# A change to a kernel

A Trainium2 kernel in raw Bass. Each change is traced through the code before it is run; then its result is given, and at the end why.

## The inputs

From the reference program:

~~~python
D_MODEL = 1024
BATCH = 1
SEQ = 256
DEPTH = 2
HEAD_DIM = 64
MOBA_HEADS = (D_MODEL // 2) // HEAD_DIM
MOBA_WIDTH = MOBA_HEADS * HEAD_DIM
DIFF_HEADS = (D_MODEL // 2) // (2 * HEAD_DIM)
DIFF_V_DIM = 2 * HEAD_DIM
DIFF_WIDTH = DIFF_HEADS * DIFF_V_DIM
MIX_WIDTH = MOBA_WIDTH + DIFF_WIDTH
IN_WIDTH = 3 * MOBA_WIDTH + 3 * DIFF_WIDTH
MOBA_BLOCK = 256
MOBA_TOPK = 3
MOBA_Q_CHUNK = 64
DENSE_Q_BLOCK = 128
ROPE_THETA = 500000.0
ROPE_DIM = HEAD_DIM // 4
D_FF = -(-(8 * D_MODEL) // (3 * 256)) * 256
N_MOD = 6
EPS = 1e-6
N_MEM = 256
D_MIX = D_MODEL
SB_HEADS = 8
SB_HEAD_DIM = (D_MIX // 2) // SB_HEADS
SB_WIDTH = SB_HEADS * SB_HEAD_DIM
SB_BLOCK = 128
RET_HEADS = 4
RET_HEAD_DIM = (D_MIX // 2) // RET_HEADS
RET_WIDTH = RET_HEADS * RET_HEAD_DIM
RET_CHUNK = 128
ROPE_BASE = 10000.0
IN_COLS = 3 * SB_WIDTH + 4 * RET_WIDTH
XA_HEADS = 4
XA_HEAD_DIM = D_MODEL // XA_HEADS
PEER_HEADS = 8
PEER_NKEYS = 128
PEER_N_EXPERTS = PEER_NKEYS * PEER_NKEYS
PEER_DQ = 256
def setup_inputs(seed=0):
    out = dict(first_inputs(seed))
    for name, value in second_inputs(seed + 1).items():
        if name != "x":
            out[name + "_2"] = value
    return out
def setup_inputs(seed=0):
    import zlib
    import numpy as np
    out = dict(_drawn_inputs(seed))
    spreads = {}
    factors = {'norm_mix': 3.203,
     'moba_q_norm': 5.181,
     'moba_k_norm': 5.237,
     'moba_out_norm': 3.075,
     'diff_q_norm': 4.977,
     'diff_k_norm': 4.772,
     'diff_subln': 3.96,
     'norm_ffn': 3.014,
     'mix_norm_2': 3.706,
     'sb_norm_2': 4.706,
     'ret_norm_2': 6.039,
     'xa_norm_2': 8.0,
     'mem_norm_2': 8.0,
     'peer_norm_2': 10.475,
     'final_norm_2': 31.993}
    for name, (base, spread) in spreads.items():
        noise = np.random.default_rng([zlib.crc32(name.encode()), seed]).standard_normal(out[name].shape)
        drawn = base * np.exp(spread * noise) if base else spread * noise
        out[name] = __import__('jax').numpy.asarray(drawn.astype(out[name].dtype))
    for name, factor in factors.items():
        out[name] = (out[name] * factor).astype(out[name].dtype)
    return out
~~~

## The kernel

This version passes the check below. Parts that the changes do not touch are left out, as marked.

~~~python
import math
from contextlib import ExitStack
import numpy as np
import concourse.bass as bass
from concourse import mybir
P = 128
F32 = mybir.dt.float32
F32R = mybir.dt.float32r
U32 = mybir.dt.uint32
BF16 = mybir.dt.bfloat16
F16 = mybir.dt.float16
I32 = mybir.dt.int32
# ... lines 13 to 16 left out
D = 1024
DEPTH = 2
FF = 2816
# ... lines 20 to 26 stand in the diff
C1 = 6.28125
C2 = 0.0019350051879882812
C3 = 2.0 * math.pi - C1 - C2
ROUND = 12582912.0
# ... lines 31 to 33 left out
    def mark(self, key):
        self.n += self.by
        if not self.known:
            self.value[key] = self.n
        return self.sem, self.by
    def at(self, key):
        return self.sem, self.value[key] if self.known else 1
    def has(self, key):
        return key in self.value
class Counting:
    def step(self, *a, **k):
# ... lines 45 to 51 stand in the diff
        self.both, self.hi, self.lo = x, v[:, :, 0], v[:, :, 1]
class Waits:
    def __init__(self, e):
        self.e, self.past = e, {}
    def wait_ge(self, sem, value):
        if self.past.get(sem, 0) < value:
            self.past[sem] = value
            self.e.wait_ge(sem, value)
class Banks:
# ... lines 61 to 64 left out
    def take(self, key, b):
# ... lines 66 to 68 left out
        before = self.held.get(b)
# ... lines 70 to 72 left out
    def pair(self, key):
        self.turn += self.turn % 2
        b = 4 + self.turn % 4
        self.turn += 2
        before = [self.held.get(b), self.held.get(b + 1)]
        self.held[b] = self.held[b + 1] = key
        self.where[key] = b
        return b, before
class Gates:
# ... lines 82 to 90 stand in the diff
    def wunits(name, l, n):
        return [("w", a[name][l, i]) for i in range(n)]
# ... lines 93 to 130 left out
def program(nc, a, out):
    ctx = ExitStack()
    signals = []
    def signal(name, by=1):
        s = Signal(ctx.enter_context(nc.semaphore(name)), by)
        signals.append(s)
        return s
    base = 16512
    arena = ctx.enter_context(nc.sbuf_tensor("arena", [P, (229344 - base) // 4], F32))
    def at(name, off, n, dt):
        return nc.alloc_sbuf_tensor_at(name, [P, n], dt, offset=base + off)
    RAW = at("raw", 0, NRAW * UN, F32)
    HI = at("whi", 24576, NSP * UN, F32R)
    LO = at("wlo", 40960, NSP * UN, F32R)
    HT = Halves(at("ht", 57344, 2 * UN, F32R)[:, :])
    OH = [[at(f"oh0{i}", 73728 + 4 * (29696 + 1024 * i), 2048, F16) for i in range(3)],
          [at("oh1a", 65536, 2048, F16), at("oh1b", 65536 + 4096, 2048, F16)]]
    AG = at("big", 73728, 32768, F32)
# ... lines 149 to 155 left out
    PS = ctx.enter_context(nc.psum_tensor("banks", [P, 4096], F32))
    bank = [PS[:, i * 512:(i + 1) * 512] for i in range(8)]
    banks = Banks()
    def psum(key):
        return bank[banks.where.get(key, 0)]
    def parts(key):
# ... lines 162 to 169 stand in the diff
        return HI[:, k % NSP * UN:(k % NSP + 1) * UN]
    def wlo(k):
        return LO[:, k % NSP * UN:(k % NSP + 1) * UN]
# ... lines 173 to 179 left out
    MODC = SM[:, 1168:1232]
# ... lines 181 to 190 left out
    MACC = {(0, 0): ag(6144, 2048), (0, 1): ag(6144, 2048), (0, 2): ag(4096, 1024), (0, 3): ag(27648, 1024),
# ... lines 192 to 204 left out
    ROPE = ag(10496, 512)
    PRQ, PRV, QKT, PR, PTR, OO = 13312, 17408, 19456, 23552, 25088, 26624
# ... lines 207 to 209 left out
    SBQ, SBK, RQ, RK, RT = 8960, 9984, 11008, 12032, 13056
    SBV, RV, SRG, RING, OO2, KT, VM = 15104, 16128, 17152, 18176, 21248, 23296, 25344
    QTX, PB, PTB = 8960, 13056, 14592
# ... lines 213 to 220 stand in the diff
    lead = [u for u, x in enumerate(units) if x[0] == "m" and x[2:4] == (0, 0)]
    side = [u for u, x in enumerate(units) if x[0] == "m" and x[2:4] in ((0, 3), (1, 0), (1, 1))]
    main = [u for u in range(len(units)) if u not in {*lead, *side}]
    slot = {u: (RAW[:, i % NRAW * UN:(i % NRAW + 1) * UN], i % NRAW, i // NRAW) for i, u in enumerate(main)}
# ... lines 225 to 236 left out
    first, n = {}, 0
    for name, count in stages:
        first[name] = n
        n += count
    total = n
# ... lines 242 to 247 left out
    before = {x: ends[y] for x, y in zip(chain[1:] + ["end"], chain)}
# ... lines 249 to 254 left out
    d_kout = signal("k_out", 16)
    d_kseam = signal("k_seam_out", 16)
    d_kvout = [signal(f"kv_out{l}", 16) for l in range(DEPTH)]
    d_kv, d_k2, d_keys = signal("kv_in", 16), signal("in_const2", 16), signal("in_keys", 16)
# ... lines 259 to 264 stand in the diff
        "act_hi", "act_took", "act_squared", "act_part_hi", "act_setup", "act_soft"))
    lo, took_v, part_lo, mac, v_set, normal, v_soft, roped_v, top, hot = (signal(x) for x in (
# ... lines 267 to 279 stand in the diff
    def normed(on, name, c):
        if name[0] in ("mix1", "ffn"):
            on.wait_ge(*part_lo.at((*name, c // 2)))
# ... lines 283 to 288 left out
    def added(on, stage, i):
        if stage[0] in ("mix1", "ffn"):
            on.wait_ge(*(p_add if i < 2 else normal).at((*stage, "x", i)))
        else:
            on.wait_ge(*took_v.at(("y", *stage, i)))
    def y_done(on, stage, i):
        on.wait_ge(*unit.at(ends[stage] if i == 3 else ("y", *stage, i)))
# ... lines 296 to 316 stand in the diff
            if took_a.has(held):
# ... lines 318 to 320 left out
        def clear(key, b=None):
# ... lines 322 to 336 left out
        def column_turns(l, part, gs, bs):
# ... lines 338 to 342 left out
            for g, b in zip(gs, bs):
                src = (MACC[l, 1][:, 1024:], MACC[l, 2])[g // 2] if part else MACC[l, 0][:, g // 2 * 1024:]
# ... lines 345 to 349 left out
        def gate_row(l, g, bs=(None, None), part=(0, 1)):
            on.wait_ge(*mac.at((l, 3, 3) if g else (l, 1, 7)))
            src = MACC[l, 3] if g else MACC[l, 1]
            for q in part:
                b = clear(("mg", l, g, q), bs[q])
                e.matmul(bank[b][:, :], ONES, src[:, q * 512:(q + 1) * 512], start=True, stop=True).then_inc(
                    *modsum.mark((l, "gate", g, q)))
        def take():
            k = used[0]
# ... lines 359 to 367 stand in the diff
                if q == 0:
# ... lines 369 to 402 stand in the diff
            m.then_inc(*unit.mark(k))
        def a_unit(key, M, ready, between=None, b=None, head=False, low=None):
# ... lines 405 to 409 left out
            for n, q in ((n, q) for q in range(8) for n in range(2)) if head else ((n, q) for n in range(2) for q in range(8)):
                if n == 0:
                    ready(q)
                e.matmul(o[n], h[:, q, c[n]], M.hi[:, q], start=n == 0 and q == 0, stop=False,
                         skip_group_check=True)
                m = e.matmul(o[n], h[:, q, c[n]], M.lo[:, q], start=False, stop=False,
                             skip_group_check=True)
                if (n, q) == (0, 7) and between is not None:
                    between()
# ... lines 419 to 425 stand in the diff
                                 skip_group_check=True)
            m.then_inc(*unit.mark(k))
            return k
        def b_unit(keys, M, half, ready, b=(None, None), between=None, middle=None):
# ... lines 430 to 434 left out
            for pair in range(2):
# ... lines 436 to 438 left out
                for t in range(2):
                    for q in (2 * pair, 2 * pair + 1):
                        o = slice(t * 128, (t + 1) * 128)
                        e.matmul(psum(keys[t])[:, :], M.hi[:, half * 4 + q, o], h[:, q, :], start=half == 0 and q == 0,
                                 stop=False, skip_group_check=True)
                        m = e.matmul(psum(keys[t])[:, :], M.lo[:, half * 4 + q, o], h[:, q, :], start=False, stop=False,
                                     skip_group_check=True)
# ... lines 446 to 452 stand in the diff
                    m = e.matmul(psum(keys[t])[:, :], M.hi[:, half * 4 + q, o], w[:, q, :], start=False,
                                 stop=half == 1 and q == 3, skip_group_check=True)
            m.then_inc(*unit.mark(k))
        def c_unit(stage, M, o, opens, closes, ready, between=None):
# ... lines 457 to 459 left out
            def high(i):
                if opens:
                    clear(("y", *stage, i), i)
                for q in range(2):
                    x = slice(i // 2 * 128, i // 2 * 128 + 128)
                    c = slice(i % 2 * 512, (i % 2 + 1) * 512)
                    e.matmul(bank[i][:, :], M.hi[:, o + q, x], h[:, q, c], start=opens and q == 0, stop=False,
                             skip_group_check=True)
                    m = e.matmul(bank[i][:, :], M.lo[:, o + q, x], h[:, q, c], start=False, stop=False,
                                 skip_group_check=True)
                if i == 3:
                    m.then_inc(*hi_read.mark(k))
            def low(i):
                for q in range(2):
                    x = slice(i // 2 * 128, i // 2 * 128 + 128)
                    m = e.matmul(bank[i][:, :], M.hi[:, o + q, x], w[:, q, i % 2 * 512:(i % 2 + 1) * 512], start=False,
                                 stop=closes and q == 1, skip_group_check=True)
                if i == 3:
                    m.then_inc(*unit.mark(k))
# ... lines 479 to 485 stand in the diff
                    high(i)
                    low(i)
# ... lines 488 to 494 stand in the diff
            b = clear((*name, q), b)
            for k in range(2):
                for t in range(2):
                    o = bank[b][:, k * 256 + t * 128:k * 256 + t * 128 + 128]
# ... lines 499 to 626 left out
        def project(name, stage, o, between=None):
# ... lines 628 to 828 left out
        def peer(l):
            name = ("peer", l)
            turn_rows(name, 1)
            def ready(q):
                normed(on, ("pn", l), q)
            def turn_normed(q):
                on.wait_ge(*took_a.at(("xn", l, 1)))
                turn(("pn", l), q, XN2, None, (q + 1) % 4)
            for i in range(9):
# ... lines 838 to 844 stand in the diff
                    on.wait_ge(*took_v.at(("pq", l, h)))
# ... lines 846 to 854 left out
            def gate(half, g):
# ... lines 856 to 859 left out
                on.wait_ge(*hot.at((l, half, g)))
# ... lines 861 to 863 left out
                m.then_inc(*gated.mark((l, half, g)))
            plan = Gates()
            for u in range(64):
                if u == GATES:
                    for t in range(2):
                        b = clear(("top", l, t), t)
                        on.wait_ge(*top.at((l, "final")))
# ... lines 871 to 888 stand in the diff
                    for g in plan.step(second_pace(v))[0]:
                        gate(1, g)
                if v == 31:
# ... lines 892 to 897 stand in the diff
            first_mixer(l)
            feed_forward(l)
        for l in range(DEPTH):
# ... lines 901 to 903 left out
    def scalar(e, on):
        at, used = [0], [0]
        def upto(k):
            while at[0] <= min(k, total - 1):
                j = at[0]
                at[0] += 1
                u = place_of[j]
# ... lines 911 to 917 stand in the diff
            used[0] += 1
            upto(k + 1)
            return k
        def squares(name, slot_, src, junk, ready, part=range(4)):
            ss = ST[:, 16 * slot_:16 * slot_ + 4]
            for i in part:
# ... lines 924 to 926 left out
                e.activation(junk[:, (i % 2) * 512:(i % 2 + 1) * 512], src[:, i * 512:(i + 1) * 512], ACT.Square,
                             scale=1.0 / 32, accum_out=ss[:, i:i + 1]).then_inc(*squared.mark((*name, i)))
        def turn_scaled(key, scale, M, free):
            on.wait_ge(*turned.at(key))
            free()
            for k in range(2):
# ... lines 933 to 943 stand in the diff
                if q % 2:
# ... lines 945 to 957 left out
        def copy(dst, key, ready):
            ready()
            e.copy(dst, psum(key)[:, :]).then_inc(*took_a.mark(key))
# ... lines 961 to 964 left out
        def softmax(key, spans, scales, dst, st):
            on.wait_ge(*v_soft.at((*key, "nb")))
            for i, (c0, c1) in enumerate(spans):
                nb, sm = ST[:, st + 3 * i + 1:st + 3 * i + 2], ST[:, st + 3 * i + 2:st + 3 * i + 3]
                e.activation(dst[:, c0:c1], psum(key)[:, c0:c1], ACT.Exp, bias=nb, scale=scales[i],
                             accum_out=sm).then_inc(*took_a.mark(key))
# ... lines 971 to 1270 left out
        def peer(l):
# ... lines 1272 to 1279 left out
            def rows_normed():
                on.wait_ge(*inv.at(name))
                on.wait_ge(*squared.at((*name, 3)))
                for t in range(2):
                    e.activation(XN2[:, t * 1024:(t + 1) * 1024], XA[:, t * 1024:(t + 1) * 1024], ACT.Copy,
                                 scale=RMS[:, t:t + 1]).then_inc(*took_a.mark(("xn", l, t)))
            def exponent():
                g = ag(II, 768).rearrange("p (t w k) -> p t w k", t=2, w=3)[:, :, 2]
                on.wait_ge(*top.at((l, "soft")))
                e.activation(g, g, ACT.Exp).then_inc(*a_soft.mark(("gate", l)))
            for i in range(9):
# ... lines 1291 to 1295 left out
                for q in {2: (0, 1, 2), 3: (3,)}.get(i, ()):
                    turn_scaled(("pn", l, q), gcols(l, 4), HT, lambda: on.wait_ge(*unit.at(last_h[0])))
                since()
                if i < 8:
# ... lines 1300 to 1306 stand in the diff
                    since()
                    for t in range(2):
                        e.activation(ag(SC + (i - 1) * 512 + t * 256, 256), psum(key)[:, t * 256:(t + 1) * 256], ACT.Copy,
# ... lines 1310 to 1323 stand in the diff
                if u == GATES - 1:
# ... lines 1325 to 1329 left out
                if u == 63:
                    mm1 = k
                    split_weights(0)
# ... lines 1333 to 1344 stand in the diff
        squares(("m", 0), 1, MEM, ag(10240, 1024), lambda i: on.wait_ge(*d_mem[i // 2].at(0)))
# ... lines 1346 to 1359 left out
    def vector(e, on):
        at, used = [0], [0]
        def upto(k):
            through(place_of[k] + 1 if k < total else len(units))
        def through(n):
            while at[0] < n:
                u = at[0]
# ... lines 1367 to 1372 stand in the diff
                    e.tensor_tensor(wlo(j), slot[u][0], whi(j).bitcast(F32), ALU.subtract).then_inc(*lo.mark(j))
# ... lines 1374 to 1444 left out
        def rest(key, scale, M):
            ps = psum(key)
            on.wait_ge(*took_a.at(key))
            for k in range(2):
                part = key if k else (*key, "even")
# ... lines 1450 to 1462 stand in the diff
                key = (*name, q)
# ... lines 1464 to 1544 left out
                def wide(c0, c1):
                    return table[:, :, c0:c1].unsqueeze(2).broadcast_to([P, 2, 8, c1 - c0])
# ... lines 1547 to 1717 left out
            def weights(h):
                key = ("ret", l, h)
                on.wait_ge(*scored.at(key))
                on.wait_ge(*p_mul.at(("r", l, 3)))
                on.wait_ge(*d_k2.at(l))
                e.tensor_tensor(ag(RT + h * 384, 384), psum(key)[:, 0:384], ag(DT + h * 384, 384), ALU.mult).then_inc(
                    *took_v.mark(key))
# ... lines 1725 to 1882 left out
            e.tensor_scalar(u1, bp, 4, None, ALU.logical_shift_right).then_inc(*top.mark((l, "row", h)))
# ... lines 1884 to 1917 left out
        def shares(l):
            for _ in slots_summed(l, 7):
                pass
            gv, _ = slot_gates()
            ss, ri = (ag(SS + 16 * i, 16).rearrange("p (t h) -> p t h", t=2) for i in range(2))
            on.wait_ge(*a_soft.at(("gate", l)))
            e.tensor_reduce(ss, gv, X, ALU.add).then_inc(*top.mark((l, "total")))
# ... lines 1925 to 1927 left out
            e.tensor_tensor(gv, gv, ri.unsqueeze(3).broadcast_to([P, 2, 8, 16]), ALU.mult).then_inc(
                *top.mark((l, "final")))
        def slots_turned(l, t):
# ... lines 1931 to 1933 left out
            row, col, gate = (ps[:, i * 128:(i + 1) * 128].unsqueeze(2).broadcast_to([P, 128, 2]) for i in range(3))
            n = slice(t * 128, (t + 1) * 128)
            e.tensor_scalar(GHI[:, n], gate, 1024.0, None, ALU.mult).then_inc(*top.mark((l, "g", t)))
            e.tensor_copy(TI[:, n], row).then_inc(*top.mark((l, "i", t)))
            e.tensor_copy(TJ[:, n], col).then_inc(*top.mark((l, "j", t)))
            on.wait_ge(*top.at((l, "g", t)))
            e.scalar_tensor_tensor(GLO[:, n], gate, 1024.0, GHI[:, n], ALU.mult, ALU.subtract).then_inc(
                *took_v.mark(key))
        def one_hot(l, half, g):
            n = len(OH[half])
            w = OH[half][g % n]
            A = w[:, 0:1024].rearrange("p (t i c) -> p t i c", t=8, c=2)
            B = w[:, 1024:2048].rearrange("p (h t j c) -> p h t j c", h=2, t=8, c=2)
# ... lines 1947 to 1952 stand in the diff
            if g >= n:
                on.wait_ge(*gated.at((l, half, g - n)))
            e.tensor_tensor(B[:, 1], count(IOTAH[:, half * 64:half * 64 + 64], 32), of(TJ, 32), ALU.is_equal).then_inc(
                *hot.mark((l, half, g, "j")))
            e.tensor_tensor(A, count(IOTAH[:, :], 64), of(TI, 64), ALU.is_equal).then_inc(*hot.mark((l, half, g, "i")))
            on.wait_ge(*hot.at((l, half, g, "j")))
            e.tensor_tensor(B[:, 0], B[:, 1], of(GHI, 32), ALU.mult).then_inc(*hot.mark((l, half, g, "high")))
# ... lines 1960 to 1966 stand in the diff
            e.scalar_tensor_tensor(v, product, 1.0 / 1024, v, ALU.mult,
                                   ALU.mult).then_inc(*took_v.mark(key))
        def gate_step(l, half, due, new):
# ... lines 1970 to 1973 left out
        def peer(l):
# ... lines 1975 to 1980 left out
            def some(us):
                us += spent[0]
                while us > 0:
                    cost = next(steps, None)
                    if cost is None:
                        break
                    us -= cost
                spent[0] = min(us, 0.0)
            for i in range(9):
# ... lines 1990 to 1992 left out
                if i:
                    joined(ag(QT + (i - 1) * 512, 512), ("pq", l, i - 1))
                for q in {2: (0, 1, 2), 3: (3,)}.get(i, ()):
                    rest(("pn", l, q), gcols(l, 4), HT)
# ... lines 1997 to 2006 stand in the diff
                activated(u - 1)
                if u == GATES - 2:
                    some(1e9)
                    exponents(l)
                if u == GATES - 1:
                    shares(l)
# ... lines 2013 to 2025 stand in the diff
            for v in range(64):
                if v < 31:
                    gate_step(l, 1, *plan.step(second_pace(v)))
                if v == 31:
                    while plan.left():
# ... lines 2031 to 2036 stand in the diff
        def angles():
            w0, w1 = (ag(8928 + 32 * i, 32) for i in range(2))
            v0, v1 = (x.rearrange("p (t c f) -> p t c f", t=2, c=2) for x in (w0, w1))
            step = [0]
            def done():
                step[0] += 1
                return v_set.mark(("angle", step[0]))
            def wait():
                on.wait_ge(*v_set.at(("angle", step[0])))
            on.wait_ge(*d_pos.at(0))
            e.tensor_copy(POSF, POSI.bitcast(I32)).then_inc(*done())
            wait()
            on.wait_ge(*d_c1.at(0))
            for t in range(2):
                for c in range(2):
                    e.tensor_scalar(w0[:, t * 16 + c * 8:t * 16 + c * 8 + 8], INV, POSF[:, t:t + 1], None,
                                    ALU.mult).then_inc(*done())
            wait()
            e.tensor_scalar(v1[:, :, 0], v0[:, :, 0], 1.0 / (2 * math.pi), 0.25, ALU.mult, ALU.add).then_inc(*done())
# ... lines 2056 to 2134 left out
    def gpsimd(e, on):
# ... lines 2136 to 2163 left out
        def second_mixer(l):
# ... lines 2165 to 2184 left out
            for table in (sinc, cosc):
                e.tensor_tensor(pair(table), pair(table), ROWS, ALU.mult).then_inc(*p_mul.mark(("tables", l)))
            on.wait_ge(*p_mul.at(("tables", l)))
            for i in range(14):
# ... lines 2189 to 2196 left out
                if i in (7, 9):
# ... lines 2198 to 2205 stand in the diff
                    on.wait_ge(*top.at((l, "tif", h)))
                    for t in range(2):
# ... lines 2208 to 2213 stand in the diff
            first_mixer(l)
            feed_forward(l)
        for l in range(DEPTH):
# ... lines 2217 to 2220 left out
    def sync(e, on):
        at, used = [0], [0]
        def fetch(order, i, n):
            if i >= len(order):
                return
            u = order[i]
# ... lines 2227 to 2233 stand in the diff
        def upto(k):
            while at[0] < len(units) and (k >= total or at[0] <= place_of[k]):
# ... lines 2236 to 2239 left out
        def gate_bias(l, g):
            e.dma_start(GATE[g], a["bgate"][l, g].partition_broadcast(P)).then_inc(*d_gate[g].mark(l))
# ... lines 2242 to 2246 left out
        def halves(dst, src, done, key):
            for t in range(2):
                e.dma_start(dst[:, t * 1024:(t + 1) * 1024], src[t * P:(t + 1) * P, :]).then_inc(*done[t].mark(key))
# ... lines 2250 to 2349 left out
    for engine in (tensor, scalar, vector, gpsimd, sync):
# ... lines 2351 to 2379 left out
def lay_out(v):
    v = {k: np.asarray(x) for k, x in v.items()}
    L = DEPTH
    asc = np.ascontiguousarray
# ... lines 2384 to 2416 left out
    return {
# ... lines 2418 to 2427 left out
        "wq": a_form(v["xa_wq_2"]), "wo": c_form(v["xa_wo_2"]), "pwq": a_form(v["peer_wq_2"]),
# ... lines 2429 to 2434 stand in the diff
    from concourse.bass_utils import run_bass_kernel_spmd
# ... lines 2436 to 2443 left out
~~~

## The check

Each version is built for the chip and then run in the instruction-level simulator with its race detector on. The run must end, and the outputs must be finite and agree with the reference within bounds. A version can fail by a data race, a semaphore race, a deadlock, NaN or inf, wrong values, a read of memory that it has not written, or a refusal by the build. The simulator fills memory that was never written with NaN and refuses most reads of bytes that still belong to an earlier tile.

## Change 1, to the kernel above

~~~diff
--- before.py
+++ after.py
@@ -20,7 +20,13 @@
 EPS = 1e-6
 UN = 2048
 NRAW = 3
-GATES = 32
+GATES = 36
+FEW = 16
+NT = 256 - FEW
+SUB = P // FEW
+NG = NT // 8
+RINGS = 4
+POOLED = (37, 40, 43, 46, 49, 52, 55, 58)
 NSP = 2
 NEG = -1e30
 LOW = -3.0e38
@@ -45,7 +51,7 @@
         return self
     matmul = transpose = activation = copy = tensor_tensor = tensor_scalar = tensor_copy = memset = step
     scalar_tensor_tensor = tensor_reduce = reciprocal = max = max_index = match_replace = step
-    affine_select = dma_start = wait_ge = then_inc = step
+    affine_select = dma_start = indirect_dma_start = wait_ge = then_inc = step
 class Halves:
     def __init__(self, x):
         v = x.rearrange("p (c h n) -> p c h n", h=2, n=256)
@@ -82,9 +88,9 @@
     def __init__(self):
         self.n, self.made = 0, []
     def left(self):
-        return self.n < 32 or self.made
+        return self.n < NG or self.made
     def step(self, k):
-        done, self.made = self.made, list(range(self.n, min(32, self.n + k)))
+        done, self.made = self.made, list(range(self.n, min(NG, self.n + k)))
         self.n += len(self.made)
         return done, self.made
 def lists(a):
@@ -162,8 +168,10 @@
         b = banks.where.get(key, 0)
         v = PS[:, b * 512:(b + 2) * 512].rearrange("p (n h c) -> p n h c", n=2, h=2)
         return v[:, :, 0], v[:, :, 1]
-    def pair(x):
-        return x.rearrange("p (c n) -> p c n", n=256)
+    def pair(x, n=256):
+        return x.rearrange("p (c n) -> p c n", n=n)
+    def experts(j):
+        return ag(2 * NT * j, 2 * NT)
     def ag(o, n):
         return AG[:, o:o + n]
     def whi(k):
@@ -213,8 +221,12 @@
     QT, KY, SC = 13312, 17408, 19456
     TV, TIU, TIF, BV, BP, AF, BF = (23552 + 512 * i for i in range(7))
     E1, E2, RP, II, SS = 27136, 29184, 31232, 31744, 32512
+    HREP, ACC, ROWS_OF, PICK = 2048, 3072, 4096, 4096 + 1024 * RINGS
+    SLOTS, IDU, IDV, DOTS, IDF, IDC = (PICK + 128 + FEW * i for i in (0, 3, 4, 5, 6, 7))
+    DENSE = -(-(IDC + FEW) // (2 * NT)) - 1
     def gcols(l, i):
         return COLS[:, l * 64 + 24 + i * 8:l * 64 + 32 + i * 8]
+    a = {**a, "vrow": a["pv"].rearrange("l v p (c d) -> (l v p c) d", c=2)}
     units = lists(a)
     place_of = [u for u, x in enumerate(units) if x[0] == "w"]
     number = {u: k for k, u in enumerate(place_of)}
@@ -259,6 +271,9 @@
     d_spill = [signal(f"spill{t}", 16) for t in range(2)]
     d_back = [signal(f"back{t}", 16) for t in range(2)]
     d_out = [signal(f"out{i}", 16) for i in range(4)]
+    d_few, d_ids, d_slots, d_rep, d_gain, d_pick = (signal(f"few_{x}", 16) for x in (
+        "out", "ids_out", "slots_in", "rows_in", "gain_in", "pick_in"))
+    d_row = [signal(f"few_row{i}", 16) for i in range(RINGS)]
     unit, hi_read, turned, scored, valued, modsum, gated, row_free = (signal(x) for x in (
         "pe_unit", "pe_hi_read", "pe_turned", "pe_scored", "pe_valued", "pe_modsum", "pe_gated", "pe_row_free"))
     hi, took_a, squared, part_hi, a_set, a_soft = (signal(x) for x in (
@@ -267,13 +282,20 @@
         "dve_lo", "dve_took", "dve_part_lo", "dve_mod", "dve_setup", "dve_norm", "dve_soft", "dve_rope", "dve_top",
         "dve_hot"))
     inv, p_add, p_keep, p_mul = (signal(x) for x in ("pool_inverse", "pool_add", "pool_keep", "pool_mul"))
+    p_lo, p_ids, p_rep, p_zero = (signal(x) for x in ("pool_lo", "pool_ids", "pool_rows", "pool_zero"))
+    few = signal("dve_few")
     kv_scratch = [nc.dram_tensor(f"kvs{l}", [P, 4096], F32, kind="Internal").ap() for l in range(DEPTH)]
     scratch = nc.dram_tensor("xs", [2 * P, D], F32, kind="Internal").ap()
+    few_rows = [nc.dram_tensor(f"fewr{l}", [P, D], F32, kind="Internal").ap() for l in range(DEPTH)]
+    few_ids = [nc.dram_tensor(f"fewi{l}", [FEW, 3 * P], F32, kind="Internal").ap() for l in range(DEPTH)]
+    pooled = {first["pu", l] + u for l in range(DEPTH) for u in POOLED}
+    def low_at(k):
+        return (p_lo if k in pooled else lo).at(k)
     def landed(on, u):
         _, i, n = order_of[u]
         on.wait_ge(d_raw[slot[u][1]].sem, 16 * (i // n + 1))
     def fence(on, stage):
-        on.wait_ge(*lo.at(min(before[stage] + 1, total - 1)))
+        on.wait_ge(*low_at(min(before[stage] + 1, total - 1)))
         if stage == ("mix2", 0):
             on.wait_ge(*d_kvout[1].at(1))
             on.wait_ge(*d_kseam.at(1))
@@ -296,21 +318,27 @@
     def down_of(l, i):
         return first["ffn", l] + (4 + 3 * i if i < 10 else 32)
     def pace(u):
-        return 3 if u % 8 == 1 else 2 if u % 2 else 0
+        return 2 if u % 16 == 1 else 1
     def second_pace(v):
         return 2 if v % 2 == 0 else 0
+    def dots_due(v):
+        return 1 if 31 <= v < 47 else 0
+    def adds_due(v):
+        return 0 if v < 48 or v > 60 else 2 if v % 4 == 1 else 1
     def region(on, l, u):
         if u < 12:
             for t in range(2):
                 on.wait_ge(*d_spill[t].at(l))
             normed(on, ("pn", l), 7)
-        if u >= 26:
+            on.wait_ge(*d_few.at(l))
+        if 2 * NT * (u + 1) > QT:
             on.wait_ge(*scored.at(("ps", l, 7)))
-        if u >= 38:
+        if 2 * NT * (u + 1) > SC:
             on.wait_ge(*took_v.at(("top", l, 1)))
-        if u >= 58:
-            on.wait_ge(*took_v.at(("hot", l, 0, 31)))
-            on.wait_ge(*gated.at((l, 0, 31)))
+            on.wait_ge(*d_ids.at(l))
+        if u >= 61:
+            on.wait_ge(*took_v.at(("hot", l, 0, NG - 1)))
+            on.wait_ge(*gated.at((l, 0, NG - 1)))
     def tensor(e, on):
         used = [0]
         def evicted(held):
@@ -359,9 +387,12 @@
             used[0] += 1
             on.wait_ge(*hi.at(k))
             return k
-        def wide_unit(key, M, ready, between=None, head=False):
+        def wide(b, t):
+            return bank[b].rearrange("p (h n) -> p h n", h=2)[:, :, 0:t]
+        def wide_unit(key, M, ready, between=None, head=False, t=256):
             k = take()
             b, held = banks.pair(key)
+            x = M.both.rearrange("p (q h n) -> p q h n", h=2, n=256)[:, :, :, 0:t]
             h, w = whi(k).rearrange("p (k n) -> p k n", k=8), wlo(k).rearrange("p (k n) -> p k n", k=8)
             c = [slice(n * 128, (n + 1) * 128) for n in range(2)]
             for n, q in ((n, q) for q in range(8) for n in range(2)) if head else ((n, q) for n in range(2) for q in range(8)):
@@ -369,34 +400,33 @@
                     evicted(held[n])
                 if n == 0:
                     ready(q)
-                m = e.matmul(bank[b + n], h[:, q, c[n]], M.both[:, q * 512:(q + 1) * 512], start=q == 0, stop=False,
-                             skip_group_check=True)
+                m = e.matmul(wide(b + n, t), h[:, q, c[n]], x[:, q], start=q == 0, stop=False, skip_group_check=True)
                 if (n, q) == (0, 7) and between is not None:
                     between()
             m.then_inc(*hi_read.mark(k))
-            on.wait_ge(*lo.at(k))
+            on.wait_ge(*low_at(k))
             for n in range(2):
                 for q in range(8):
-                    m = e.matmul(bank[b + n][:, 0:256], w[:, q, c[n]], M.hi[:, q], start=False, stop=q == 7,
+                    m = e.matmul(bank[b + n][:, 0:t], w[:, q, c[n]], x[:, q, 0], start=False, stop=q == 7,
                                  skip_group_check=True)
             m.then_inc(*unit.mark(k))
             return k
-        def wide_unit_by_rows(key, M, free):
+        def wide_unit_by_rows(key, M, free, t=256):
             k = take()
             b, held = banks.pair(key)
+            x = M.both.rearrange("p (q h n) -> p q h n", h=2, n=256)[:, :, :, 0:t]
             h, w = whi(k).rearrange("p (k n) -> p k n", k=8), wlo(k).rearrange("p (k n) -> p k n", k=8)
             c = [slice(n * 128, (n + 1) * 128) for n in range(2)]
             for n in range(2):
                 evicted(held[n])
-            on.wait_ge(*lo.at(k))
+            on.wait_ge(*low_at(k))
             for q in range(8):
                 for n in range(2):
-                    m = e.matmul(bank[b + n], h[:, q, c[n]], M.both[:, q * 512:(q + 1) * 512], start=q == 0, stop=False,
-                                 skip_group_check=True)
+                    m = e.matmul(wide(b + n, t), h[:, q, c[n]], x[:, q], start=q == 0, stop=False, skip_group_check=True)
                 if q == 7:
                     m.then_inc(*hi_read.mark(k))
                 for n in range(2):
-                    m = e.matmul(bank[b + n][:, 0:256], w[:, q, c[n]], M.hi[:, q], start=False, stop=q == 7,
+                    m = e.matmul(bank[b + n][:, 0:t], w[:, q, c[n]], x[:, q, 0], start=False, stop=q == 7,
                                  skip_group_check=True)
                 if q in free:
                     m.then_inc(*row_free.mark((*key[1:], q)))
@@ -419,7 +449,7 @@
             m.then_inc(*hi_read.mark(k))
             if low is not None:
                 low()
-            on.wait_ge(*lo.at(k))
+            on.wait_ge(*low_at(k))
             for n in range(2):
                 for q in range(8):
                     m = e.matmul(o[n], w[:, q, c[n]], M.hi[:, q], start=False, stop=q == 7,
@@ -446,7 +476,7 @@
             m.then_inc(*hi_read.mark(k))
             if between is not None:
                 between()
-            on.wait_ge(*lo.at(k))
+            on.wait_ge(*low_at(k))
             for t in range(2):
                 for q in range(4):
                     o = slice(t * 128, (t + 1) * 128)
@@ -479,7 +509,7 @@
                 elif closes:
                     m.then_inc(*unit.mark(("y", *stage, i)))
             if closes:
-                on.wait_ge(*lo.at(k))
+                on.wait_ge(*low_at(k))
                 for i in range(4):
                     if i == 3 and between is not None:
                         between()
@@ -488,7 +518,7 @@
                 return
             for i in range(4):
                 high(i)
-            on.wait_ge(*lo.at(k))
+            on.wait_ge(*low_at(k))
             for i in range(4):
                 low(i)
         def turn(name, q, src, dg, b=None):
@@ -838,7 +868,7 @@
                 if i < 8:
                     wide_unit(("pq", l, i), RAWT, lambda q: normed(on, name, q), head=i == 0)
                 else:
-                    wide_unit(("a", l, 0), HT, ready)
+                    wide_unit(("a", l, 0), HT, ready, t=NT)
                 if i:
                     h = i - 1
                     b = clear(("ps", l, h), h % 4)
@@ -871,18 +901,18 @@
                         for i in range(3):
                             m = e.transpose(bank[b][:, i * 128:(i + 1) * 128], ag(II + (t * 3 + i) * 128, 128), IDN)
                         m.then_inc(*turned.mark(("top", l, t)))
-                if u == 58:
+                if u == 61:
                     while plan.left():
                         for g in plan.step(2)[0]:
                             gate(0, g)
-                due = plan.step(pace(u))[0] if GATES < u < 58 else []
+                due = plan.step(pace(u))[0] if GATES < u < 61 else []
                 def between():
                     for g in due:
                         gate(0, g)
                 if u == 63:
-                    wide_unit_by_rows(("a", l, u), HT, (1, 3))
+                    wide_unit_by_rows(("a", l, u), HT, (1, 3), t=NT)
                 elif u:
-                    wide_unit(("a", l, u), HT, ready, between)
+                    wide_unit(("a", l, u), HT, ready, between, t=NT)
             plan = Gates()
             for v in range(64):
                 if v < 31:
@@ -892,6 +922,14 @@
                     while plan.left():
                         for g in plan.step(2)[0]:
                             gate(1, g)
+                if v == 0:
+                    on.wait_ge(*p_zero.at(l))
+                if v == 62:
+                    on.wait_ge(*d_pick.at(l))
+                    on.wait_ge(*few.at((l, "added", FEW - 1)))
+                    for c in range(2):
+                        e.matmul(bank[2 + c][:, :], ag(PICK, 128), ag(ACC + c * 512, 512), start=False, stop=False,
+                                 skip_group_check=True)
                 c_unit(name, HT, (v % 2) * 2, v == 0, v == 63, lambda: on.wait_ge(*part_lo.at(("w", l, v))),
                        None if l else lambda: turn_rows(("mix2", 1), 0))
         for l in range(DEPTH):
@@ -911,7 +949,7 @@
                 landed(on, u)
                 if j >= NSP:
                     on.wait_ge(*hi_read.at(j - NSP))
-                    on.wait_ge(*lo.at(j - NSP))
+                    on.wait_ge(*low_at(j - NSP))
                 e.activation(whi(j), slot[u][0], ACT.Copy).then_inc(*hi.mark(j))
         def take():
             k = used[0]
@@ -933,11 +971,11 @@
                 c = 2 * key[-1] + k
                 e.activation(M.hi[:, c], psum(key)[:, k * 256:(k + 1) * 256], ACT.Copy,
                              scale=scale[:, c:c + 1]).then_inc(*took_a.mark(key))
-        def split(dst, src, key):
-            e.activation(dst, pair(src), ACT.Copy).then_inc(*part_hi.mark(key))
-        def apart(dst, key, k):
+        def split(dst, src, key, n=256):
+            e.activation(dst, pair(src, n), ACT.Copy).then_inc(*part_hi.mark(key))
+        def apart(dst, key, k, n=256):
             on.wait_ge(*unit.at(k))
-            e.copy(pair(dst), parts(key)[0]).then_inc(*took_a.mark(key))
+            e.copy(pair(dst, n), parts(key)[0][:, :, 0:n]).then_inc(*took_a.mark(key))
         def turn_moved(name, l, part, free):
             bias, scale = shifts(l, part)
             for q in range(4):
@@ -1300,7 +1338,7 @@
                     apart(ag(QT + i * 512, 512), ("pq", l, i), k)
                 else:
                     region(on, l, 0)
-                    apart(ag(0, 512), ("a", l, 0), k)
+                    apart(experts(0), ("a", l, 0), k, NT)
                 if i:
                     key = ("ps", l, i - 1)
                     on.wait_ge(*scored.at(key))
@@ -1310,14 +1348,14 @@
                                      scale=RMS[:, t:t + 1]).then_inc(*took_a.mark(key))
             def split_weights(v):
                 if v < 64:
-                    on.wait_ge(*took_v.at(("hot", l, v // 32, 31)))
+                    on.wait_ge(*took_v.at(("hot", l, v // 32, NG - 1)))
                     if v < 2:
                         on.wait_ge(*row_free.at((l, 63, 2 * v + 1)))
                     else:
                         on.wait_ge(*unit.at(mm1 + v - 1))
-                    split(HT.hi[:, (v % 2) * 2:(v % 2) * 2 + 2], ag(v * 512, 512), ("w", l, v))
+                    split(HT.hi[:, (v % 2) * 2:(v % 2) * 2 + 2, 0:NT], experts(v), ("w", l, v), NT)
             def gelu(u):
-                x = ag(u * 512, 512)
+                x = experts(u)
                 on.wait_ge(*took_v.at(("a", l, u)))
                 e.activation(x, x, ACT.Gelu).then_inc(*a_soft.mark(("gelu", l, u)))
             for u in range(1, 64):
@@ -1333,12 +1371,15 @@
                     split_weights(1)
                     upto(k + 2)
                 region(on, l, u)
-                apart(ag(u * 512, 512), ("a", l, u), k)
+                apart(experts(u), ("a", l, u), k, NT)
             gelu(63)
             for v in range(64):
                 k = take()
                 if v:
                     split_weights(v + 1)
+                if v == 48:
+                    on.wait_ge(*few.at((l, "dot", FEW - 1)))
+                    e.activation(ag(DOTS, FEW), ag(DOTS, FEW), ACT.Gelu).then_inc(*a_soft.mark(("few", l)))
             last_h[0] = k
         on.wait_ge(*d_cols.at(0))
         e.activation(COND, CC, ACT.Silu).then_inc(*a_set.mark("cond"))
@@ -1367,6 +1408,8 @@
                 at[0] += 1
                 if units[u][0] == "w":
                     j = number[u]
+                    if j in pooled:
+                        continue
                     on.wait_ge(*hi.at(j))
                     if j >= NSP:
                         on.wait_ge(*unit.at(j - NSP))
@@ -1450,13 +1493,13 @@
                 c = 2 * key[-1] + k
                 e.scalar_tensor_tensor(M.lo[:, c], ps[:, k * 256:(k + 1) * 256], scale[:, c:c + 1],
                                        M.hi[:, c].bitcast(F32), ALU.mult, ALU.subtract).then_inc(*took_v.mark(part))
-        def split(M, c, src, key):
+        def split(M, c, src, key, n=256):
             on.wait_ge(*part_hi.at(key))
-            e.tensor_tensor(M.lo[:, c:c + 2], pair(src), M.hi[:, c:c + 2].bitcast(F32), ALU.subtract).then_inc(
-                *part_lo.mark(key))
-        def joined(dst, key):
+            e.tensor_tensor(M.lo[:, c:c + 2, 0:n], pair(src, n), M.hi[:, c:c + 2, 0:n].bitcast(F32),
+                            ALU.subtract).then_inc(*part_lo.mark(key))
+        def joined(dst, key, n=256):
             on.wait_ge(*took_a.at(key))
-            e.tensor_tensor(pair(dst), parts(key)[1], pair(dst), ALU.add).then_inc(*took_v.mark(key))
+            e.tensor_tensor(pair(dst, n), parts(key)[1][:, :, 0:n], pair(dst, n), ALU.add).then_inc(*took_v.mark(key))
         def turn_moved(name, l, part, free, between=None):
             bias, scale = shifts(l, part)
             def moved(q):
@@ -1947,6 +1990,7 @@
             of = lambda x, m: x[:, 8 * g:8 * g + 8].unsqueeze(2).broadcast_to([P, 8, m, 2])
             count = lambda x, m: x.rearrange("p (n c) -> p n c", c=2).unsqueeze(1).broadcast_to([P, 8, m, 2])
             on.wait_ge(*took_v.at(("top", l, 1)))
+            on.wait_ge(*d_ids.at(l))
             on.wait_ge(*v_set.at("iota"))
             if half:
                 on.wait_ge(*unit.at(ends["peer", l] - 64))
@@ -1960,7 +2004,7 @@
             e.tensor_tensor(B[:, 1], B[:, 1], of(GLO, 32), ALU.mult).then_inc(*hot.mark((l, half, g)))
         def weigh(l, half, g):
             key = ("hot", l, half, g)
-            v = AG[:, :].rearrange("p (j t) -> p j t", t=256)[:, half * 64:half * 64 + 64, 8 * g:8 * g + 8]
+            v = AG[:, 0:P * NT].rearrange("p (j t) -> p j t", t=NT)[:, half * 64:half * 64 + 64, 8 * g:8 * g + 8]
             product = psum(key)[:, :].rearrange("p (t j) -> p j t", t=8)
             on.wait_ge(*a_soft.at(("gelu", l, 32 * half + 31)))
             on.wait_ge(*gated.at((l, half, g)))
@@ -1997,10 +2041,10 @@
                 if i:
                     some(3.0 if i > 1 else 0.0)
             def activated(u):
-                joined(ag(u * 512, 512), ("a", l, u))
+                joined(experts(u), ("a", l, u), NT)
             plan = Gates()
             for u in range(1, 64):
-                if u == 58:
+                if u == 61:
                     while plan.left():
                         gate_step(l, 0, *plan.step(2))
                 take()
@@ -2013,13 +2057,45 @@
                 if u == GATES:
                     slots_turned(l, 0)
                     slots_turned(l, 1)
-                if GATES < u < 58:
+                if GATES < u < 61:
                     gate_step(l, 0, *plan.step(pace(u)))
                 if u < GATES - 2:
-                    some(2.4)
+                    some(2.2)
             def split_weights(v):
                 if v < 64:
-                    split(HT, (v % 2) * 2, ag(v * 512, 512), ("w", l, v))
+                    split(HT, (v % 2) * 2, experts(v), ("w", l, v), NT)
+            def row(m):
+                r = m % RINGS
+                on.wait_ge(*d_row[r].at((l, m)))
+                return ag(ROWS_OF + 1024 * r, 1024)
+            def dot(n):
+                x = row(n)
+                on.wait_ge(*p_rep.at(l))
+                e.scalar_tensor_tensor(x, x, 1.0, ag(HREP, 1024), ALU.mult, ALU.mult,
+                                       accum_out=ag(DOTS + n, 1)).then_inc(*few.mark((l, "dot", n)))
+            def weights():
+                on.wait_ge(*a_soft.at(("few", l)))
+                e.tensor_tensor(ag(DOTS, FEW), ag(DOTS, FEW), ag(SLOTS + 2 * FEW, FEW), ALU.mult).then_inc(
+                    *few.mark((l, "weights")))
+            def add_row(n):
+                x = row(FEW + n)
+                w, acc = ag(DOTS + n, 1), ag(ACC, 1024)
+                if n == 0:
+                    on.wait_ge(*few.at((l, "weights")))
+                    e.tensor_scalar(acc, x, w, None, ALU.mult).then_inc(*few.mark((l, "added", n)))
+                    return
+                on.wait_ge(*few.at((l, "added", n - 1)))
+                e.scalar_tensor_tensor(acc, x, w, acc, ALU.mult, ALU.add).then_inc(*few.mark((l, "added", n)))
+            rows_in = [0, 0]
+            def sparse(v):
+                for _ in range(dots_due(v)):
+                    dot(rows_in[0])
+                    rows_in[0] += 1
+                if v == 48:
+                    weights()
+                for _ in range(adds_due(v)):
+                    add_row(rows_in[1])
+                    rows_in[1] += 1
             split_weights(0)
             activated(63)
             plan = Gates()
@@ -2031,6 +2107,7 @@
                         gate_step(l, 1, *plan.step(2))
                 split_weights(v + 1)
                 take()
+                sparse(v)
             for t in range(2):
                 on.wait_ge(*d_back[t].at(l))
             add(name, None)
@@ -2198,8 +2275,58 @@
                     rotary(i - 6)
             head_inverse(("o2", l, 0), 8, 168)
             head_inverse(("o2", l, 1), 4, 200)
+        def ids(l):
+            slots = ag(SLOTS, 3 * FEW).rearrange("p (w n) -> p w n", w=3)
+            e.dma_start(ag(SLOTS, 3 * FEW), few_ids[l].rearrange("t (s x) -> (t s) x", s=SUB)).then_inc(*d_slots.mark(l))
+            e.dma_start(ag(HREP, 1024), few_rows[l]).then_inc(*d_rep.mark(l))
+            e.dma_start(ag(ACC, 1024), a["gpeer"][l].partition_broadcast(P)).then_inc(*d_gain.mark(l))
+            e.dma_start(ag(PICK, 128), a["pick"]).then_inc(*d_pick.mark(l))
+            i, j = slots[:, 0], slots[:, 1]
+            f, c = ag(IDF, FEW), ag(IDC, FEW)
+            idu, idv = (ag(x, FEW).bitcast(U32) for x in (IDU, IDV))
+            step = [0]
+            def done():
+                step[0] += 1
+                return p_ids.mark((l, step[0]))
+            def wait():
+                on.wait_ge(*p_ids.at((l, step[0])))
+            on.wait_ge(*d_slots.at(l))
+            e.tensor_scalar(f, i, 128.0, float(l * P * P), ALU.mult, ALU.add).then_inc(*done())
+            wait()
+            e.tensor_tensor(f, f, j, ALU.add).then_inc(*done())
+            wait()
+            e.tensor_copy(idu, f).then_inc(*p_ids.mark((l, "u")))
+            e.tensor_scalar(c, j, 0.5, -0.25, ALU.mult, ALU.add).then_inc(*done())
+            wait()
+            e.tensor_scalar(c, c, ROUND, None, ALU.add).then_inc(*done())
+            wait()
+            e.tensor_scalar(c, c, -ROUND, None, ALU.add).then_inc(*done())
+            wait()
+            e.tensor_scalar(c, c, 254.0, float(l * P * P), ALU.mult, ALU.add).then_inc(*done())
+            wait()
+            e.tensor_tensor(c, c, j, ALU.add).then_inc(*done())
+            e.tensor_scalar(f, i, 2.0, None, ALU.mult).then_inc(*done())
+            wait()
+            e.tensor_tensor(c, c, f, ALU.add).then_inc(*done())
+            wait()
+            e.tensor_copy(idv, c).then_inc(*p_ids.mark((l, "v")))
+            on.wait_ge(*d_rep.at(l))
+            on.wait_ge(*d_gain.at(l))
+            e.tensor_tensor(ag(HREP, 1024), ag(HREP, 1024), ag(ACC, 1024), ALU.mult).then_inc(*p_rep.mark(l))
+        def gathered(l, m):
+            r, n = m % RINGS, m % FEW
+            if m >= RINGS:
+                x = m - RINGS
+                on.wait_ge(*few.at((l, "dot", x) if x < FEW else (l, "added", x - FEW)))
+            table, at_ = ((a["urow"], IDU), (a["vrow"], IDV))[m // FEW]
+            on.wait_ge(*p_ids.at((l, "v")))
+            e.indirect_dma_start(ag(ROWS_OF + 1024 * r, 1024), None, table,
+                                 bass.IndirectOffsetOnAxis(ag(at_ + n, 1).bitcast(U32), 0)).then_inc(*d_row[r].mark((l, m)))
         def peer(l):
             inverse(("peer", l), 0)
+            on.wait_ge(*took_a.at(("xn", l, 1)))
+            e.dma_start(few_rows[l].rearrange("(t s) n -> t s n", s=SUB),
+                        AG[P - FEW:P, 3072:4096].unsqueeze(1).broadcast_to([FEW, SUB, D])).then_inc(*d_few.mark(l))
             for h in range(8):
                 for w in range(2):
                     on.wait_ge(*top.at((l, "pick", h, w)))
@@ -2208,6 +2335,24 @@
                         eh = ag(E2 + h % 2 * 1024 + w * 512 + t * 256, 256).rearrange("p (k a) -> p k a", k=16)
                         tf = ag(TIF + t * 256 + (2 * h + w) * 16, 16).unsqueeze(1).broadcast_to([P, 16, 16])
                         e.tensor_tensor(eh, eh, tf, ALU.mult).then_inc(*p_mul.mark((l, "pick", h, w)))
+            on.wait_ge(*top.at((l, "final")))
+            for w in range(3):
+                o = II + 384 + w * P
+                e.dma_start(few_ids[l].rearrange("t (s w n) -> t w s n", s=SUB, w=3)[:, w],
+                            AG[P - FEW:P, o:o + P].rearrange("t (s n) -> t s n", s=SUB)).then_inc(*d_ids.mark(l))
+            for u in POOLED:
+                j = first["pu", l] + u
+                on.wait_ge(*hi.at(j))
+                on.wait_ge(*unit.at(j - NSP))
+                e.tensor_tensor(wlo(j), slot[place_of[j]][0], whi(j).bitcast(F32), ALU.subtract).then_inc(*p_lo.mark(j))
+            on.wait_ge(*row_free.at((l, 63, 3)))
+            e.memset(HT.both.rearrange("p (q n) -> p q n", n=256)[:, 0:8, NT:256].bitcast(F32), 0.0).then_inc(*p_zero.mark(l))
+            on.wait_ge(*d_ids.at(l))
+            on.wait_ge(*d_few.at(l))
+            on.wait_ge(*part_lo.at(("w", l, DENSE)))
+            ids(l)
+            for m in range(2 * FEW):
+                gathered(l, m)
         inverse(("m", 0), 1)
         inverse(("mix1", 0), 0)
         for l in range(DEPTH):
@@ -2227,7 +2372,7 @@
             if i >= n:
                 x = order[i - n]
                 if units[x][0] == "w":
-                    on.wait_ge(*lo.at(number[x]))
+                    on.wait_ge(*low_at(number[x]))
                 else:
                     on.wait_ge(*mac.at(units[x][2:]))
             e.dma_start(slot[u][0], units[u][1]).then_inc(*d_raw[slot[u][1]].mark(u))
@@ -2429,6 +2574,8 @@
         "keys": asc(v["peer_keys_2"].reshape(L, 16, P, P).transpose(0, 3, 1, 2)).reshape(L, P, UN),
         "pu": asc(v["peer_u_2"].reshape(L, P, 64, 2, 8, P).transpose(0, 2, 5, 4, 3, 1)).reshape(L, 64, P, UN),
         "pv": asc(v["peer_v_2"].reshape(L, P, 64, UN).transpose(0, 2, 1, 3)), "gfin": v["final_norm_2"],
+        "urow": asc(v["peer_u_2"].reshape(L * P * P, D)), "gpeer": asc(v["peer_norm_2"]),
+        "pick": (P - FEW + np.arange(P)[:, None] // SUB == np.arange(P)[None, :]).astype(np.float32),
     }
 def kernel(**inputs):
     import concourse.bacc as bacc
~~~

### Trace

1. Hunks in order.
- Constants: GATES 32→36; FEW=16, NT=240, SUB=8, NG=30, RINGS=4, eight POOLED units.
- Counting gains `indirect_dma_start`; Gates counts to NG.
- `pair(x, n)` and `experts(j)=ag(480*j,480)`; new AG offsets HREP to IDC; DENSE; `vrow`.
- New semaphores d_few, d_ids, d_slots, d_rep, d_gain, d_pick, d_row[4], p_lo, p_ids, p_rep, p_zero, few; DRAM few_rows and few_ids; `low_at`.
- `pace`, `dots_due`, `adds_due`, `region` thresholds.
- Tensor: strided 240-wide units in banks 4–7, flush at 61, PICK matmuls into banks 2 and 3.
- Scalar and vector: 240-wide apart/joined/split, a small Gelu, dots and adds.
- Pool: two spill DMAs, eight lo splits, HT tail memset, id arithmetic, 32 gathers.
- Sync waits through `low_at`; lay_out adds urow, gpeer, pick.

2. Space of the experts. 64·480 = 30720 of AG's 32768 floats. OH[0] starts at 29696. Unit 60 spans 28800..29280 and unit 61 spans 29280..29760, so `if u >= 61` is the first overlap. It waits for `("hot", l, 0, NG - 1)` and its gate matmul. QT=13312: unit 27 ends at 13440, so the wait begins at u=27. SC=19456: unit 40 ends at 19680, so top/1 is waited from u=40. Thresholds agree with the addresses.

3. Gate plan. u=37..60 gives 24 steps, with u=49 making 2, so 25 are made; at u=61 tensor and vector both loop until `left()` is empty, reaching 30. Second half: even v=0..28 makes 2 each, 30 in all, and the last are returned at v=29. Does scalar's u=61 wait close a cycle? Vector and tensor flush before their unit 61, the gates use psum filled from gelu(31) long past, and unit 60's inputs do not need scalar's copy of 61. No cycle.

4. 240-wide matmul. `x[:, q]` is [P,2,240], and `wide(b,t)` is [P,2,240] in one bank. The low pass writes `bank[b+n][:,0:240]` with `x[:, q, 0]`, equal to the old `M.hi[:, q]`. Columns 240..255 of each half are unwritten; `apart` and `joined` read `[:, :, 0:n]` with n=240 only. `weigh` views `AG[:,0:30720]` as (j t), t=240: 128 j by 240, and g=29 ends at column 240.

5. HT as weights. The splits write 0:240, while c_unit reads 128 columns twice per row set, so 240..255 would hold old activations. Pool waits `row_free (l,63,3)`, that is, all matmuls through q=3, then memsets `(q n)` blocks 0:8. These are c=0..3, hi and lo. Tensor waits `p_zero.at(l)` at v=0. OH[1] begins 8192 bytes into HT, at c=4, so it is untouched. The scalar and vector split bytes are disjoint from the memset.

6. Pooled splits. Pool waits `hi.at(j)` and `unit.at(j - NSP)`, so wlo(j) is free of readers of j−2. Vector skips j, and its j+2 waits `unit.at(j)`. Scalar's whi, sync's raw slot and every shown tensor wait use `low_at`. Could lo(j+1) finishing before p_lo(j) mislead someone? Each visible waiter names its own unit. The fence's unit lies at a stage boundary, not in 37..58. A remaining `lo.at` in omitted lines cannot be judged. Pool reaches unit 37 after top/final, which vector makes at u=35, so no circular wait forms. The stage key ("pu", l) is in omitted lines.

7. Spill of the few tokens. Tokens 240..255 are partitions 112..127 of tile 1. `AG[P-FEW:P, 3072:4096]` goes to few_rows repeated 8 times; XN2's definition is omitted, but the offset fits tile 1 of a tensor at 2048. Pool waits xn/1, and region waits d_few before unit 0, so the overwrite is ordered. few_ids: `II+384+w*P` is t=1 of the (t,w,n) layout. Three DMAs mark d_ids, and the key keeps the last value, 48 for l=0, so the wait is the full count as the Trainium skill's DMA page demands. `one_hot` waits d_ids before OH[0][2], at 31744, overwrites II.

8. Reuse of AG. ROWS_OF 4096..8192, PICK 8192..8320, SLOTS 8320..8368, IDU 8368, IDV 8384, DOTS 8400, IDF 8416, IDC 8432..8448. DENSE = ceil(8448/480)−1 = 17, and unit 17 ends at 8640. Pool waits part_lo (w,l,17), which follows scalar's part_hi, so both readers of units 0..17 are finished. The second-half weigh starts at 15360. Close.

9. Could 480-wide units break an omitted wait? d_back reloads the old x; its sync wait is in omitted lines, and a unit number tied to 512 floats would be one short around 1920..2048. The printed lines do not show it, so it stays a risk and not a finding.

10. Ids. slots is [128,48] with row (t s) and columns (w n). u = 128i + j + 16384l. pv's layout puts expert (i, j=2v+c) at 16384l + 256v + 2i + c = 16384l + 254v + j + 2i. For floor(j/2), 0.5j−0.25 is rounded with ROUND=1.5·2^23: j=5 gives 2.25→2, j=4 gives 1.75→2. The code's 254·c + base + j + 2i matches. Every dependent step waits p_ids; f is overwritten after the counted copy to idu. The Trainium skill's GPSIMD page asks for such waits only across cores, yet they are present anyway.

11. Rings. m≥4 waits dot(m−4) or added(m−20) before refilling slot m%4. m=4 waits dot(0), m=19 waits dot(15), m=31 waits added(11). Each d_row semaphore has one DMA in flight, because dot or add_row waited for the previous one. dot also waits p_rep, and pool's read of ACC precedes p_rep, so add_row(0) overwrites ACC safely. Pool's gathers and vector's waits form a chain without return.

12. Schedule of the sparse part. dots: v=31..46, 16. Scalar at v=48 waits dot 15, then Gelu; vector's `weights` at v=48 waits it. Before that, scalar's split(49) needs unit v=47, whose part_lo vector has already made. adds: v=49, 53, 57 give 6 and ten other v in 48..60 give 10, so 16. Tensor at v=62 waits added/15 and d_pick.

13. Fold-in. pick[p,c] is 1 where 112 + p//8 == c, so `PICK.T @ ACC` sums eight partitions into tokens 112..127 of tile 1. c_unit's banks for i//2=1 are 2 and 3. start=False adds onto the open group, whose v=0 matmul started it. Gate weights are unscaled here, and the dense path removes its 1024. HREP multiplies xn by peer_norm, the analogue of gcols(l,4).

14. Legality. Pool touches no PSUM in the new lines. ACC and PICK are F32 operands, a legal matmul pair. DMA partitions starting at 112 step only in dim 0. The memset bitcasts F32R to F32; whether the builder wants a rounded producer is not stated by the Trainium skill, and zero needs no rounding. `scalar_tensor_tensor` with accum_out and the U32 index column are new forms with no contrary rule in view. All new bytes have a writer before the first read.

15. Weighing. No printed line gives a certain fault. The riskiest new access is the gather into ROWS_OF over dense weights, closed by `on.wait_ge(*part_lo.at(("w", l, DENSE)))`. Next is the HT tail, closed by p_zero. Residual risk is the omitted d_back wait and the builder's treatment of new operand forms. The forecast is a pass.

Verdict before the run: it passes the check (chance of passing: 77 in 100).

### Result

The version passed the check. It also gave the right result on a Trainium2 chip.

## Why change 1 passed

A near version was refused by the build:

~~~text
AssertionError: tensor_scalar on nc.gpsimd: op0=bitwise_and and op1=bypass must each be one of bypass, add, subtract, mult, max, min, is_equal, is_gt, is_ge, is_le, is_lt, the Pool engine's TENSOR_SCALAR op set (neuron-cc: NCC_IXCG966 "Instruction engine check failed (Pool)"; a bit-vector op pair is a Vector-engine-only form there, NCC_IBIR766). not_equal and the bit-vector ops run on nc.vector.tensor_scalar; divide, pow, mod and abs_max on neither engine's tensor_scalar
  line 2505, in <lambda>: block.gpsimd(lambda e: gpsimd(e, Waits(e)))
  line 2365, in gpsimd: peer(l)
  line 2354, in peer: ids(l)
  line 2301, in ids: e.tensor_scalar(idv, idv, 1, None, ALU.bitwise_and).then_inc(*done())
~~~

From that version to this one:

~~~diff
--- before.py
+++ after.py
@@ -2297,14 +2297,13 @@
             wait()
             e.tensor_copy(idu, f).then_inc(*p_ids.mark((l, "u")))
-            e.tensor_copy(idv, j).then_inc(*done())
+            e.tensor_scalar(c, j, 0.5, -0.25, ALU.mult, ALU.add).then_inc(*done())
             wait()
-            e.tensor_scalar(idv, idv, 1, None, ALU.bitwise_and).then_inc(*done())
+            e.tensor_scalar(c, c, ROUND, None, ALU.add).then_inc(*done())
             wait()
-            e.tensor_copy(c, idv).then_inc(*done())
+            e.tensor_scalar(c, c, -ROUND, None, ALU.add).then_inc(*done())
             wait()
-            e.tensor_scalar(c, c, -127.0, float(l * P * P), ALU.mult, ALU.add).then_inc(*done())
-            e.tensor_scalar(f, j, 128.0, None, ALU.mult).then_inc(*done())
+            e.tensor_scalar(c, c, 254.0, float(l * P * P), ALU.mult, ALU.add).then_inc(*done())
             wait()
-            e.tensor_tensor(c, c, f, ALU.add).then_inc(*done())
+            e.tensor_tensor(c, c, j, ALU.add).then_inc(*done())
             e.tensor_scalar(f, i, 2.0, None, ALU.mult).then_inc(*done())
             wait()
~~~

The row index for the second table needs floor(j/2), computed on the Pool engine in `ids`. The near version took the low bit with `e.tensor_scalar(idv, idv, 1, None, ALU.bitwise_and)`. The build refused it: the message lists the arithmetic and comparison ops allowed for this instruction there and calls a bit-vector pair Vector-engine-only. That rule comes from the message.

The passing lines use only mult and add. `e.tensor_scalar(c, j, 0.5, -0.25, ALU.mult, ALU.add)`, then adding `ROUND` and `-ROUND` in separate counted steps, rounds to floor(j/2): j=4 gives 1.75→2, j=5 gives 2.25→2. Then 254·2 + j + 2i equals 256·2 + (j−4) + 2i, which is the row of `vrow`. The near version's −127·(j&1) + 128·j gives the same number, so the two differ in legality and not in value.

The other large risk is loading few-token data over dense activations. `ids` and the gathers write AG 2048 to 8448, and `on.wait_ge(*part_lo.at(("w", l, DENSE)))`, with DENSE = 17 and unit 17 ending at 8640, holds them until those units are split.

The trace in hindsight. Step 10 decided the value of the index and step 8 the reuse of AG; both recount correctly. Step 14 checked memory and operand forms but not the Pool op list, which is the rule the near version broke.

Step 1 is false in "two spill DMAs": one goes to `few_rows` and three to `few_ids`, four in all. Step 3 is false in "psum filled from gelu(31)": the gate matmul fills that bank from the one-hots, and `weigh` only waits for that Gelu.

The pass settles for this kernel the doubts of step 9 on the left-out d_back wait, of step 6 on left-out `lo.at` waits, and of step 14 on the memset's bitcast and the accum_out and U32 index forms. Step 7 rested on the left-out XN2.

To carry over. When index arithmetic is moved onto the Pool engine, check each `tensor_scalar` op against that engine's op set, and check by hand that an arithmetic substitute for a bit operation rounds correctly for even and odd inputs.
